# A change to a kernel

A Trainium2 kernel in Tile for eight cores. Each change is traced through the code before it is run; then its result is given, and at the end why.

## The inputs

From the reference program:

~~~python
D_MODEL = 2048
BATCH = 1
SEQ = 256
DEPTH = 2
N_A = DEPTH // 2
N_B = DEPTH - N_A
DIFF_HEADS = 16
DIFF_HEAD_DIM = D_MODEL // DIFF_HEADS // 2
DIFF_V_DIM = 2 * DIFF_HEAD_DIM
SB_HEADS = 16
SB_HEAD_DIM = D_MODEL // SB_HEADS
D_FF = -(-8 * D_MODEL // (3 * 256)) * 256
N_BUCKETS = 32
MAX_DISTANCE = 128
Q_BLOCK = 128
RMS_EPS = 1e-5
kernel_name = "yoco_diff_stickbreaking_trunk"
_drawn_inputs = setup_float32
def setup_float32(seed: int = 0) -> dict:
    key = jax.random.key(0)
    ks = jax.random.split(key, 20)
    D, F = D_MODEL, D_FF
    f32 = jnp.float32
    def w(k, shape, fan_in):
        return jax.random.normal(k, shape, f32) * (fan_in ** -0.5)
    def gain(k, shape):
        return 1.0 + 0.02 * jax.random.normal(k, shape, f32)
    return {
        "x": jax.random.normal(ks[0], (BATCH, SEQ, D), f32),
        "rel_bias": 0.5 * jax.random.normal(ks[1], (N_BUCKETS, DIFF_HEADS), f32),
        "attn_norm_g": gain(ks[2], (DEPTH, D)),
        "ffn_norm_g": gain(ks[3], (DEPTH, D)),
        "diff_w_qkv": w(ks[4], (N_A, D, 3 * D), D),
        "diff_w_o": w(ks[5], (N_A, D, D), D),
        "diff_lambda_q1": 0.1 * jax.random.normal(ks[6], (N_A, DIFF_HEAD_DIM), f32),
        "diff_lambda_k1": 0.1 * jax.random.normal(ks[7], (N_A, DIFF_HEAD_DIM), f32),
        "diff_lambda_q2": 0.1 * jax.random.normal(ks[8], (N_A, DIFF_HEAD_DIM), f32),
        "diff_lambda_k2": 0.1 * jax.random.normal(ks[9], (N_A, DIFF_HEAD_DIM), f32),
        "diff_subln_g": gain(ks[10], (N_A, DIFF_V_DIM)),
        "kv_norm_g": gain(ks[11], (D,)),
        "sb_w_kv": w(ks[12], (D, 2 * D), D),
        "sb_w_q": w(ks[13], (N_B, D, D), D),
        "sb_w_o": w(ks[14], (N_B, D, D), D),
        "ffn_w_gate": w(ks[15], (DEPTH, D, F), D),
        "ffn_w_up": w(ks[16], (DEPTH, D, F), D),
        "ffn_w_down": w(ks[17], (DEPTH, F, D), F),
        "final_norm_g": gain(ks[18], (D,)),
    }
def setup_float32(seed=0):
    import zlib
    import numpy as np
    out = dict(_drawn_inputs(seed))
    spreads = {}
    factors = {'ffn_norm_g': 3.427,
     'diff_lambda_q1': 2.866,
     'diff_lambda_k2': 8.0,
     'diff_subln_g': 3.328,
     'kv_norm_g': 18.65,
     'final_norm_g': 8.072}
    for name, (base, spread) in spreads.items():
        noise = np.random.default_rng([zlib.crc32(name.encode()), seed]).standard_normal(out[name].shape)
        drawn = base * np.exp(spread * noise) if base else spread * noise
        out[name] = __import__('jax').numpy.asarray(drawn.astype(out[name].dtype))
    for name, factor in factors.items():
        out[name] = (out[name] * factor).astype(out[name].dtype)
    return out
def setup_inputs():
    return {k: jnp.asarray(v).astype(jnp.bfloat16) for k, v in setup_float32(0).items()}
~~~

## The kernel

This version passes the check below. Parts that the changes do not touch are left out, as marked.

~~~python
import math
import ml_dtypes
import numpy as np
import concourse.bass as bass
from concourse import mybir
AF = mybir.ActivationFunctionType
OP = mybir.AluOpType
AX = mybir.AxisListType
F32 = mybir.dt.float32
BF = mybir.dt.bfloat16
FH = mybir.dt.float16
ET = mybir.EngineType
MESH = ("core_a", "core_b", "hbm")
GROUPS = [list(range(8))]
EPS = 1e-5
SC = 2.0 ** -5
BIG = -1.0e30
N_BUCKETS = 32
MAX_DISTANCE = 128
def input_shard_spec():
    col3 = (None, None, MESH)
# ... lines 22 to 28 stand in the diff
        "sb_w_o": col3,
        "ffn_w_gate": col3,
        "ffn_w_up": col3,
        "ffn_w_down": col3,
# ... lines 33 to 54 left out
def kernel(tc, ins, outs):
    nc = tc.nc
    x = ins["x"]
    out = outs[0]
    pid = nc.sync.partition_id()
    tabs = np.zeros((128, 3, 128), np.float32)
    tabs[:, 0, :] = np.eye(128)
    tabs[:, 1, :] = np.eye(128)[::-1]
    qi = np.arange(128)
    tabs[:, 2, :] = np.where(qi[None, :] < qi[:, None], 0.0, BIG)
# ... lines 65 to 71 stand in the diff
        if len(prev_dma) >= n:
            tc.add_manual_dep(
                d.ins,
                prev_dma[-n].ins.name,
                mybir.DependencyInfo(mybir.DependencyClass.Sync, mybir.DependencyReason.DATA),
                reason="bounded prefetch",
            )
        prev_dma.append(d)
        return d
    with (
        tc.tile_pool(name="const", bufs=1) as cp,
        tc.tile_pool(name="weights", bufs=1) as wp,
        tc.tile_pool(name="gather", bufs=1) as gp,
        tc.tile_pool(name="work", bufs=2) as kp,
        tc.tile_pool(name="dram", bufs=1, space=bass.MemoryType.DRAM) as dp,
        tc.tile_pool(name="psum", bufs=1, space=bass.MemoryType.PSUM) as pp,
        tc.manual_schedule(engines={ET.PE, ET.SP, ET.DVE, ET.Activation, ET.Pool}),
    ):
        og = [gp.tile([128, 8, 256], FH, name=f"og{t}") for t in range(2)]
# ... lines 91 to 119 stand in the diff
        bias_b = cp.tile([33, 384], BF, name="bias_b")
        nc.scalar.dma_start(out=bias_b[:], in_=bias_d[:])
# ... lines 122 to 212 stand in the diff
        for t in range(2):
            nc.gpsimd.memset(asx[t][:], 0.0)
        kT = cp.tile([128, 2, 256], FH, name="kT")
        vN = [cp.tile([128, 256], FH, name=f"vN{t}") for t in range(2)]
# ... lines 217 to 223 stand in the diff
            return pp.tile([128, 512], F32, name="mm", tag="mm", bufs=3)
        def tpt(dt, n):
            return pp.tile([128, n], dt, name="tp", tag="tp", bufs=2)
        def sct():
            return pp.tile([128, 512], F32, name="sc", tag="sc", bufs=2)
        def avt():
            return pp.tile([128, 256], F32, name="av", tag="av", bufs=1)
        def setup_small():
            ps = tpt(BF, 32)
# ... lines 233 to 254 stand in the diff
            nc.gpsimd.tensor_tensor(lp[:, 1, :], lamv[:, 2, :], lamv[:, 3, :], op=OP.mult)
            ls = cp.tile([128, 2], F32, name="ls")
            for i in range(2):
                nc.scalar.activation(lp[:, i, :], lp[:, i, :], AF.Copy, accum_out=ls[:, i:i + 1])
            le = cp.tile([128, 2], F32, name="le")
            nc.scalar.activation(le[:], ls[:], AF.Exp)
            lam_init = 0.8 - 0.6 * math.exp(-0.3 * 0)
            nc.gpsimd.tensor_tensor(nlam[:], le[:, 1:2], le[:, 0:1], op=OP.subtract)
            nc.gpsimd.tensor_scalar(nlam[:], nlam[:], -lam_init, None, op0=OP.add)
        def rsqrt(ss, eps, name, n=1):
            r = kp.tile([128, n], F32, name=f"r{name}", tag=f"r{name}")
            if eps is not None:
                nc.gpsimd.tensor_scalar(ss, ss, eps, None, op0=OP.add)
            nc.gpsimd.tensor_tensor(r[:], ss, mhalf[:, 0:n], op=OP.pow)
            return r
        def bcast(r, name):
            ps = tpt(F32, 128)
            nc.tensor.matmul(ps[:], lhsT=r[:, 0:1].to_broadcast([128, 128]), rhs=identf, start=True, stop=True)
            rbc = kp.tile([128, 128], F32, name=f"rbc{name}", tag="rbc", bufs=4)
            nc.scalar.copy(rbc[:], ps[:])
            return rbc
        def bc2(ap, n):
            return ap.unsqueeze(1).to_broadcast([ap.shape[0], n, ap.shape[1]])
        def pair(ap):
            return ap.rearrange("p (a b) -> p a b", a=2)
        class Link:
            def __init__(self, cc):
                self.cc, self.n = cc, 0
            def send(self, dst, src, pat="R p f -> S p R f"):
                sem = self.cc.sems[self.n]
                self.n += 1
                inc = self.cc.remote_dma_broadcast_einops(dst, src, remote_sem=sem, repeat=pat)
                self.cc.wait_inc(sem, inc, acquire=[dst])
        link = [None]
        def send(*a):
            link[0].send(*a)
        def proj_T(w, rhs_of, ps):
            for m in range(2):
                for j in range(16):
                    nc.tensor.matmul(
                        ps[:, m * 128:(m + 1) * 128],
                        lhsT=w[:, j, m * 128:(m + 1) * 128],
                        rhs=rhs_of(j),
                        start=j == 0,
                        stop=j == 15,
                    )
        def proj_N(w, lhs_of, ps):
            for j in range(16):
                nc.tensor.matmul(ps[:, 0:256], lhsT=lhs_of(j), rhs=w[:, j, :], start=j == 0, stop=j == 15)
        rx, rxb = [None, None], [None, None]
# ... lines 305 to 325 stand in the diff
            rx[t] = rsqrt(s1[:], None, f"x{t}")
        def resid():
            for t in range(2):
# ... lines 329 to 335 stand in the diff
            rxb[t] = bcast(rx[t], f"x{t}")
            nc.vector.tensor_tensor(
                kT[:, :, t * 128:(t + 1) * 128], pair(ps[:, 0:256]), bc2(rxb[t][:], 2), op=OP.mult
            )
        def q0(t):
            ps = mmt()
            proj_T(wqkv0[0], lambda j: xT[:, j, t * 128:(t + 1) * 128], ps)
            for s in range(2):
                P = slice(64 * s, 64 * s + 64)
                nc.vector.scalar_tensor_tensor(
                    qz[P, t, :, s, :], pair(ps[P, 0:256]), 0.125, bc2(rxb[t][P, :], 2), op0=OP.mult, op1=OP.mult
                )
        def v0(t):
            ps = mmt()
            proj_N(wqkv0[2], lambda j: xT[:, j, t * 128:(t + 1) * 128], ps)
            nc.scalar.activation(vN[t][:], ps[:, 0:256], AF.Copy, scale=rx[t][:])
        a_sb = [[None, None], [None, None]]
        pend = {}
        def scores0_a(t):
            n = 128 * (t + 1)
            vs, es = [], []
            for m in range(2):
                ps = sct()
                v = ps[:].rearrange("p (s k) -> p s k", s=2)[:, :, 0:n]
                vs.append(v)
                for s in range(2):
# ... lines 362 to 369 stand in the diff
                    nc.scalar.activation(
                        e[:, s, 0:n], v[:, s, :], AF.Exp, bias=nmx[:, s:s + 1], accum_out=sm[:, s:s + 1]
                    )
                es.append((e, sm))
# ... lines 374 to 390 stand in the diff
            for kb in range(t + 1):
                nc.tensor.transpose(
                    ps[:, kb * 128:(kb + 1) * 128], a_sb[t][m][:, kb * 128:(kb + 1) * 128], identh
                )
            nc.scalar.copy(aT[:, 0:t + 1, :], ps[:, 0:128 * (t + 1)].rearrange("p (a b) -> p a b", b=128))
            return aT
        def av0_a(t):
            aTs = [transpose_a(t, m) for m in range(2)]
            ps = avt()
            ss = kp.tile([128, 2], F32, name="sso")
            junk = kp.tile([128, 2, 128], BF, name="junko")
            for m in range(2):
                M = slice(m * 128, (m + 1) * 128)
                for kb in range(t + 1):
                    nc.tensor.matmul(
# ... lines 406 to 434 stand in the diff
            return sq
        def send_stat(t, i, sq):
            st = tpt(F32, 4)
            for c in range(2):
                nc.tensor.matmul(st[:, 0:1], lhsT=sq[:, c, :], rhs=onesb[:], start=c == 0, stop=c == 1)
            sm = kp.tile([128, 1], F32, name="stat", tag="stat", bufs=3)
            nc.scalar.copy(sm[:], st[:, 0:1])
            send(stats[t][:, i, :], sm[:], "R p o -> S p (R o)")
        def recv_r(hs, name):
            ss = kp.tile([128, 1], F32, name="ssr")
            j8 = kp.tile([128, 8], F32, name="j8")
            nc.scalar.activation(j8[:], hs, AF.Copy, bias=EPS / 8192.0, accum_out=ss[:])
# ... lines 447 to 470 stand in the diff
                        ps[:, i * 128:(i + 1) * 128], lhsT=sl[:, j], rhs=hcol(hg[t], j), start=j == 0, stop=j == 15
                    )
                if i in hooks:
                    hooks[i]()
                if pb == 0 and i == 2:
                    st["rbc"] = bcast(recv_r(stats[t][:, si, :], f"f{t}"), f"f{t}")
            rbc = st["rbc"]
            p3 = ps[:].rearrange("p (s b) -> p s b", b=128)
            def swiglu(items):
                v = []
                for g, u, dst, P, n, tg in items:
                    z = kp.tile([128, 2, 128], F32, name="z" + tg, tag="za")
                    th = kp.tile([128, 2, 128], F32, name="th" + tg, tag="tha")
                    uu = kp.tile([128, 2, 128], F32, name="uu" + tg, tag="uua")
                    v.append((z[0:P, 0:n, :], th[0:P, 0:n, :], uu[0:P, 0:n, :]))
                    nc.vector.tensor_tensor(v[-1][0], g, bc2(rbc[0:P, :], n), op=OP.mult)
                    nc.scalar.activation(v[-1][1], v[-1][0], AF.Tanh, scale=0.5)
                for (g, u, dst, P, n, tg), (zz, tt, uv) in zip(items, v):
                    ub = rbc[0:P, :] if P == 128 else rbc[64:128, :]
                    nc.vector.scalar_tensor_tensor(uv, u, 0.5 * SC, bc2(ub, n), op0=OP.mult, op1=OP.mult)
                for (g, u, dst, P, n, tg), (zz, tt, uv) in zip(items, v):
                    nc.vector.scalar_tensor_tensor(zz, tt, 1.0, zz, op0=OP.add, op1=OP.mult)
                for (g, u, dst, P, n, tg), (zz, tt, uv) in zip(items, v):
                    nc.vector.tensor_tensor(dst, zz, uv, op=OP.mult)
            pat = "R p i f -> S p R i f"
            if pb != 1:
                asend = kp.tile([128, 2, 128], FH, name="asend", tag="asend", bufs=2)
                swiglu([(p3[:, 0:2, :], p3[:, 2:4, :], asend[:], 128, 2, "a")])
                send(ag[t][pb][:], asend[:], pat)
            else:
# ... lines 501 to 503 left out
                    (p3[0:64, 2:3, :], p3[64:128, 2:3, :], asend[0:64, 1:2, :], 64, 1, "c"),
                ])
                send(ag[t][1][:], asend[:], pat)
# ... lines 507 to 524 stand in the diff
                        rhs=a,
                        start=k == 0,
                        stop=k == 43,
# ... lines 528 to 563 stand in the diff
            oms = []
            for m in range(2):
                ps = sct()
                nc.tensor.matmul(
                    ps[:, 0:n], lhsT=qT1[:, m, t * 128:(t + 1) * 128], rhs=kT1[:, m, 0:n], start=True, stop=False
                )
                nc.tensor.matmul(ps[:, n - 128:n], lhsT=identb, rhs=maskb, start=False, stop=True)
                om = kp.tile([128, 256], F32, name="om", tag="esm")
                nc.scalar.activation(om[:, 0:n], ps[:, 0:n], AF.Sigmoid, scale=-1.0)
                oms.append(om)
            for m in range(2):
                om = oms[m]
                cum = kp.tile([128, 257], F32, name="cum")
                nc.gpsimd.memset(cum[:, n:n + 1], 1.0)
                nc.vector.tensor_tensor_scan(
                    cum[:, 0:n][:, ::-1], om[:, 0:n][:, ::-1], zer[:, 0:n], 1.0, op0=OP.mult, op1=OP.add
                )
                a = kp.tile([128, 256], FH, name="a_sb", tag="a_sb", bufs=4)
                nc.vector.tensor_tensor(a[:, 0:n], cum[:, 1:n + 1], cum[:, 0:n], op=OP.subtract)
                a_sb[t][m] = a
        def av1(t):
            aTs = [transpose_a(t, m) for m in range(2)]
            ps = avt()
            for m in range(2):
                M = slice(m * 128, (m + 1) * 128)
                for kb in range(t + 1):
                    nc.tensor.matmul(
# ... lines 591 to 619 stand in the diff
            for i in range(2):
                R = slice(4 * i, 4 * i + 4)
                nc.vector.tensor_scalar_mul(of[:, R, :], fg[t][:, R, 0:128].bitcast(FH), r[:])
                nc.sync.dma_start(
# ... lines 624 to 704 stand in the diff
~~~

## The check

Each version is built for the chip and then run in the instruction-level simulator with its race detector on. The run must end, and the outputs must be finite and agree with the reference within bounds. A version can fail by a data race, a semaphore race, a deadlock, NaN or inf, wrong values, a read of memory that it has not written, or a refusal by the build. The simulator fills memory that was never written with NaN and refuses most reads of bytes that still belong to an earlier tile. Tile gives a tile its slot at its first write; tiles of one tag take their slots in the order in which the code first writes them, while other ready work may be reordered; a deadlock over slots is found when the kernel is built.

## Change 1, to the kernel above

~~~diff
--- before.py
+++ after.py
@@ -22,7 +22,6 @@
     return {
         "rel_bias": (None, MESH),
         "ffn_norm_g": (None, MESH),
-        "kv_norm_g": (MESH,),
         "final_norm_g": (MESH,),
         "diff_w_o": col3,
         "sb_w_q": col3,
@@ -65,7 +64,7 @@
     tabs_d = nc.inline_tensor(tabs.astype(ml_dtypes.bfloat16), name="tabs")
     bias_d = nc.inline_tensor(_bias_table().astype(ml_dtypes.bfloat16), name="bias_onehot")
     prev_dma = []
-    depth = [3]
+    depth = [4]
     def wload(dst, src):
         d = nc.sync.dma_start(out=dst, in_=src)
         n = depth[0]
@@ -91,29 +90,28 @@
         hg = [gp.tile([128, 8, 128], F32, name=f"hg{t}") for t in range(2)]
         stats = [gp.tile([128, 3, 8], F32, name=f"stats{t}") for t in range(2)]
         ag = [[gp.tile([128, 8, n, 128], FH, name=f"ag{i}{t}") for i, n in enumerate((2, 2, 2))] for t in range(2)]
-        kq = [gp.tile([128, 2, 8, 128], F32, name=f"kq{t}") for t in range(2)]
-        kvg = [kq[t][:, 0] for t in range(2)]
-        qg = [kq[t][:, 1] for t in range(2)]
-        flat = [kq[t][:].rearrange("p a r f -> p (a r f)") for t in range(2)]
-        fg = [flat[t][:, 0:1032].rearrange("p (r f) -> p r f", r=8) for t in range(2)]
+        fg = [gp.tile([128, 8, 129], F32, name=f"fg{t}") for t in range(2)]
+        kvg = [fg[t][:, :, 0:128] for t in range(2)]
         early = wp.tile([128, 5, 2048], BF, name="early", tag="wd")
         xn = [early[:, t] for t in range(2)]
         xT = early[:, 2:4].rearrange("p a n -> p (a n)").bitcast(FH).rearrange("p (j n) -> p j n", j=16)
         junk = early[:, 4]
-        shared = [b[:] for t in range(2) for b in (og[t], hg[t], stats[t], *ag[t], kq[t])]
+        shared = [b[:] for t in range(2) for b in (og[t], hg[t], stats[t], *ag[t], fg[t])]
         def load_xn(t):
             for hf in range(2):
                 C = slice(hf * 1024, hf * 1024 + 1024)
                 wload(xn[t][:, C], x[0, t * 128:(t + 1) * 128, C])
-        load_xn(0)
         tabs_b = cp.tile([128, 3, 128], BF, name="tabs_b")
         nc.scalar.dma_start(out=tabs_b[:], in_=tabs_d[:])
+        load_xn(0)
         grow = cp.tile([32, 128], BF, name="grow")
-        grow2 = cp.tile([32, 128], BF, name="grow2")
+        grow2 = cp.tile([64, 128], BF, name="grow2")
         rb = cp.tile([33, 2], BF, name="rb")
+        warm = cp.tile([128, 128], BF, name="warm")
+        nc.vector.memset(warm[:], 1.0)
         nc.vector.memset(rb[:], 1.0)
         nc.vector.memset(grow[:], 0.0)
-        nc.vector.memset(grow2[:], 0.0)
+        nc.gpsimd.memset(grow2[:], 0.0)
         ag_ = ins["attn_norm_g"]
         fg_ = ins["ffn_norm_g"]
         nc.scalar.dma_start(out=grow[0:16, :], in_=ag_[0].rearrange("(a b) -> a b", b=128))
@@ -122,91 +120,81 @@
         nc.scalar.dma_start(out=rb[0:32, :], in_=ins["rel_bias"][:, :])
         w_qkv = ins["diff_w_qkv"][0].rearrange("(j p) n -> p j n", p=128)
         wqkv0 = [wp.tile([128, 16, 256], BF, name=f"wqkv0_{i}") for i in range(3)]
+        def load_cols(w, src, off, n):
+            st = 16 // n
+            for q in range(n):
+                js = slice(q * st, (q + 1) * st)
+                wload(w[:, js, :], src[:, js, off])
         def load_qkv(i):
-            for hf in range(2):
-                js = slice(hf * 8, hf * 8 + 8)
-                wload(wqkv0[i][:, js, :], w_qkv[:, js, bass.ds(pid * 256 + 2048 * i, 256)])
+            load_cols(wqkv0[i], w_qkv, bass.ds(pid * 256 + 2048 * i, 256), 2)
         xs = cp.tile([128, 2, 256], BF, name="xs")
+        lamv = cp.tile([128, 4, 64], BF, name="lamv")
+        gfin = cp.tile([128, 256], BF, name="gfin")
         load_qkv(1)
-        load_xn(1)
         load_qkv(0)
         load_qkv(2)
-        nc.sync.dma_start(
-            out=xs[:],
-            in_=x[0].rearrange("(t p) n -> p t n", p=128)[:, :, bass.ds(pid * 256, 256)],
-        )
-        nc.sync.dma_start(
-            out=grow2[8:10, :],
-            in_=ag_[1:2, bass.ds(pid * 256, 256)].rearrange("o (a b) -> (o a) b", b=128),
-        )
-        lamv = cp.tile([128, 4, 64], BF, name="lamv")
-        gfin = cp.tile([128, 256], BF, name="gfin")
+        load_xn(1)
+        wload(xs[:], x[0].rearrange("(t p) n -> p t n", p=128)[:, :, bass.ds(pid * 256, 256)])
         for i, n in enumerate(("q1", "k1", "q2", "k2")):
             nc.gpsimd.dma_start(out=lamv[:, i, :], in_=ins[f"diff_lambda_{n}"][:, :].to_broadcast([128, 64]))
         def late_loads():
-            nc.gpsimd.dma_start(out=grow2[0:2, :], in_=fg_[0].rearrange("(a b) -> a b", b=128))
-            nc.gpsimd.dma_start(out=grow2[2:4, :], in_=fg_[1].rearrange("(a b) -> a b", b=128))
-            nc.gpsimd.dma_start(out=grow2[4:6, :], in_=ins["kv_norm_g"][:].rearrange("(a b) -> a b", b=128))
-            nc.gpsimd.dma_start(out=grow2[6:7, :], in_=ins["diff_subln_g"][:, :])
+            rows = lambda ap: ap.rearrange("(a b) -> a b", b=128)
+            nc.gpsimd.dma_start(out=grow2[0:2, :], in_=rows(fg_[0]))
+            nc.gpsimd.dma_start(out=grow2[2:4, :], in_=rows(fg_[1]))
+            nc.gpsimd.dma_start(out=grow2[4:5, :], in_=ins["diff_subln_g"][:, :])
+            nc.gpsimd.dma_start(out=grow2[5:21, :], in_=rows(ins["kv_norm_g"][:]))
+            nc.gpsimd.dma_start(out=grow2[21:37, :], in_=rows(ag_[1]))
             nc.gpsimd.dma_start(
                 out=gfin[:], in_=ins["final_norm_g"][:].rearrange("(a b) -> a b", a=1).to_broadcast([128, 256])
             )
+        full = slice(0, 256)
         def load_o(src, name, tag):
             w = wp.tile([128, 16, 256], BF, name=name, tag=tag)
-            s = src[0].rearrange("(j p) n -> p j n", p=128)
-            for hf in range(2):
-                js = slice(hf * 8, hf * 8 + 8)
-                wload(w[:, js, :], s[:, js, :])
+            load_cols(w, src[0].rearrange("(j p) n -> p j n", p=128), full, 4)
             return w
+        wg1 = wp.tile([128, 16, 768], BF, name="wg1")
+        wg2 = wp.tile([128, 16, 640], BF, name="wg2")
         def load_gu(layer):
             g = ins["ffn_w_gate"][layer].rearrange("(j p) n -> p j n", p=128)
             u = ins["ffn_w_up"][layer].rearrange("(j p) n -> p j n", p=128)
-            ws = []
-            for nm, lo, hi, nq in (("a", 0, 384, 4), ("m", 640, 704, 1), ("b", 384, 640, 2)):
-                w = wp.tile([128, 16, 2, hi - lo], BF, name=f"wgu{nm}{layer}", tag=f"wgu{nm}")
-                for q in range(nq):
-                    js = slice(q * 16 // nq, (q + 1) * 16 // nq)
-                    wload(w[:, js, 0, :], g[:, js, lo:hi])
-                    wload(w[:, js, 1, :], u[:, js, lo:hi])
-                ws.append(w)
-            return ws
+            for w, d0, src, lo, hi, n in (
+                (wg1, 0, g, 0, 320, 4),
+                (wg2, 0, u, 0, 256, 4),
+                (wg2, 256, g, 320, 704, 8),
+                (wg1, 320, u, 256, 704, 8),
+            ):
+                load_cols(w[:, :, d0:d0 + hi - lo], src, slice(lo, hi), n)
         def load_down(layer):
-            w = wp.tile([128, 8, 5, 256], BF, name=f"wd{layer}", tag="wd")
-            wx = wp.tile([128, 4, 256], BF, name=f"wdx{layer}", tag="wdx")
             d = ins["ffn_w_down"][layer].rearrange("(r f) n -> r f n", r=8)
             for r in range(8):
-                wload(w[:, r], d[r, 0:640, :].rearrange("(i p) n -> p i n", p=128))
+                wload(wd[:, r, 0:2], d[r, 0:256, :].rearrange("(i p) n -> p i n", p=128))
+                wload(wd[:, r, 2:5], d[r, 320:704, :].rearrange("(i p) n -> p i n", p=128))
             dx = ins["ffn_w_down"][layer].rearrange("(s e f) n -> e f s n", e=2, f=704)
             for e in range(2):
-                wload(wx[e * 64:(e + 1) * 64], dx[e, 640:704])
-            return w, wx
+                wload(wdx[e * 64:(e + 1) * 64], dx[e, 256:320])
         wo0 = load_o(ins["diff_w_o"], "wo0", "wo0")
-        wgu0 = load_gu(0)
-        depth[0] = 2
+        load_gu(0)
         def load_l1():
             w_kv = ins["sb_w_kv"][:, :].rearrange("(j p) n -> p j n", p=128)
             wk1 = wp.tile([128, 16, 256], BF, name="wk1", tag="wqkv0_1")
             wv1 = wp.tile([128, 16, 256], BF, name="wv1", tag="wqkv0_2")
-            wk = lambda w, off: [
-                wload(w[:, 8 * hf:8 * hf + 8, :], w_kv[:, 8 * hf:8 * hf + 8, bass.ds(pid * 256 + off, 256)])
-                for hf in range(2)
-            ]
-            wk(wk1, 0)
+            load_cols(wk1, w_kv, bass.ds(pid * 256, 256), 4)
             wq1 = load_o(ins["sb_w_q"], "wq1", "wqkv0_0")
-            wk(wv1, 2048)
+            load_cols(wv1, w_kv, bass.ds(pid * 256 + 2048, 256), 4)
             return wk1, wv1, wq1
         identb, flipb, maskb = tabs_b[:, 0, :], tabs_b[:, 1, :], tabs_b[:, 2, :]
         identf_t = cp.tile([128, 128], F32, name="identf")
         identf = identf_t[:]
+        idsc = cp.tile([128, 128], F32, name="idsc")
         identh_t = cp.tile([128, 128], FH, name="identh")
         identh = identh_t[:]
         onesb = cp.tile([128, 1], BF, name="onesb")
         nc.vector.memset(onesb[:], 1.0)
-        mhalf = cp.tile([128, 2], F32, name="mhalf")
+        mhalf = cp.tile([128, 4], F32, name="mhalf")
         nc.vector.memset(mhalf[:], -0.5)
         zer = cp.tile([128, 256], F32, name="zer")
         nc.gpsimd.memset(zer[:], 0.0)
-        resT = cp.tile([128, 2, 256], F32, name="resT")
+        hv, sq, rgs = [None, None], [None, None], [None, None]
         qz = cp.tile([128, 2, 2, 2, 128], FH, name="qz")
         nc.gpsimd.memset(qz[:], 0.0)
         asx = [cp.tile([128, 2, 128], FH, name=f"asx{t}") for t in range(2)]
@@ -217,7 +205,7 @@
         kT1 = cp.tile([128, 2, 256], FH, name="kT1")
         qT1 = cp.tile([128, 2, 256], FH, name="qT1")
         vN1 = [cp.tile([128, 256], FH, name=f"vN1{t}") for t in range(2)]
-        gcol = cp.tile([128, 32], F32, name="gcol")
+        gcol = cp.tile([128, 64], F32, name="gcol")
         hank = cp.tile([128, 2, 256], BF, name="hank")
         nlam = cp.tile([128, 1], F32, name="nlam")
         def mmt():
@@ -233,22 +221,26 @@
             nc.tensor.transpose(ps[:], grow[:], identb[0:32, 0:32])
             nc.vector.tensor_scalar_mul(gcol[:, 0:16], ps[:, 0:16], SC)
         def setup_g2():
-            ps = tpt(BF, 32)
-            nc.tensor.transpose(ps[:], grow2[:], identb[0:32, 0:32])
-            nc.vector.tensor_scalar_mul(gcol[:, 16:26], ps[:, 0:10], SC)
-            nc.vector.tensor_scalar_mul(gcol[:, 22:23], gcol[:, 22:23], 0.8 / SC)
-        scr = dp.tile([2, 384], BF, name="scr")
+            ps = tpt(BF, 64)
+            nc.tensor.transpose(ps[:], grow2[:], identb[0:64, 0:64])
+            nc.scalar.activation(gcol[:, 16:20], ps[:, 0:4], AF.Copy, scale=SC)
+            nc.scalar.activation(gcol[:, 20:21], ps[:, 4:5], AF.Copy, scale=0.8)
+            nc.scalar.copy(gcol[:, 21:53], ps[:, 5:37])
         def setup_bias():
             ps = mmt()
             nc.tensor.matmul(ps[0:2, 0:384], lhsT=rb[:], rhs=bias_b[:], start=True, stop=True)
             cb = cp.tile([2, 384], BF, name="cb")
             nc.vector.tensor_copy(cb[:], ps[0:2, 0:384])
+            scr = dp.tile([2, 384], BF, name="scr")
             nc.gpsimd.dma_start(out=scr[:], in_=cb[:])
-        def setup_hank():
             for m in range(2):
                 row = scr[m:m + 1, 0:256]
                 src = bass.AP(tensor=row.tensor, offset=row.offset, ap=[[1, 128], [1, 256]])
                 nc.gpsimd.dma_start(out=hank[:, m, :], in_=src)
+        def warmup(n):
+            ps = sct()
+            for _ in range(n):
+                nc.tensor.matmul(ps[:, 0:128], lhsT=warm[:], rhs=warm[:], start=True, stop=True)
         def setup_lam():
             lp = cp.tile([128, 2, 64], F32, name="lp")
             nc.gpsimd.tensor_tensor(lp[:, 0, :], lamv[:, 0, :], lamv[:, 1, :], op=OP.mult)
@@ -305,21 +297,34 @@
         def xpose(t):
             T = slice(t * 128, (t + 1) * 128)
             ss = kp.tile([128, 2], F32, name="ssx")
-            for hf in range(2):
-                C = slice(hf * 1024, hf * 1024 + 1024)
-                nc.scalar.activation(
-                    junk[:, C], xn[t][:, C], AF.Square, scale=2048.0 ** -0.5 / 32.0, accum_out=ss[:, hf:hf + 1]
-                )
+            sc = 2048.0 ** -0.5 / 32.0
+            if t == 0:
+                for hf in range(2):
+                    C = slice(hf * 1024, hf * 1024 + 1024)
+                    nc.scalar.activation(junk[:, C], xn[t][:, C], AF.Square, scale=sc, accum_out=ss[:, hf:hf + 1])
             for q in range(4):
                 ps = tpt(BF, 512)
                 for i in range(4):
                     j = q * 4 + i
                     nc.tensor.transpose(ps[:, i * 128:(i + 1) * 128], xn[t][:, j * 128:(j + 1) * 128], identb)
-                nc.vector.tensor_tensor(
-                    xT[:, q * 4:q * 4 + 4, T],
-                    ps[:].rearrange("p (a b) -> p a b", a=4),
-                    gcol[:, q * 4:q * 4 + 4].unsqueeze(2).to_broadcast([128, 4, 128]),
-                    op=OP.mult,
+                if t == 0 or q % 2 == 0:
+                    nc.vector.tensor_tensor(
+                        xT[:, q * 4:q * 4 + 4, T],
+                        ps[:].rearrange("p (a b) -> p a b", a=4),
+                        gcol[:, q * 4:q * 4 + 4].unsqueeze(2).to_broadcast([128, 4, 128]),
+                        op=OP.mult,
+                    )
+                else:
+                    for i in range(4):
+                        j = q * 4 + i
+                        nc.scalar.activation(
+                            xT[:, j, T], ps[:, i * 128:(i + 1) * 128], AF.Copy, scale=gcol[:, j:j + 1]
+                        )
+            if t == 1:
+                nc.scalar.activation(junk[:, 0:1024], xn[t][:, 0:1024], AF.Square, scale=sc, accum_out=ss[:, 0:1])
+                nc.vector.tensor_tensor_reduce(
+                    junk[:, 1024:2048], xn[t][:, 1024:2048], xn[t][:, 1024:2048], sc * sc, 0.0,
+                    OP.mult, OP.add, ss[:, 1:2],
                 )
             s1 = kp.tile([128, 1], F32, name="ssx1")
             nc.gpsimd.tensor_scalar(s1[:], ss[:, 0:1], ss[:, 1:2], EPS / 1024.0, op0=OP.add, op1=OP.add)
@@ -329,7 +334,13 @@
                 ps = tpt(BF, 256)
                 for c in range(2):
                     nc.tensor.transpose(ps[:, c * 128:(c + 1) * 128], xs[:, t, c * 128:(c + 1) * 128], identb)
-                nc.scalar.copy(resT[:, :, t * 128:(t + 1) * 128], pair(ps[:]))
+                hv[t] = kp.tile([128, 2, 128], F32, name=f"hTx{t}", tag=f"hT{t}", bufs=2)
+                nc.scalar.copy(hv[t][:], pair(ps[:]))
+        def gained(t, g0):
+            rg = kp.tile([128, 2, 128], F32, name=f"rg{t}", tag=f"rg{t}", bufs=1)
+            for c in range(2):
+                nc.scalar.activation(rg[:, c, :], hv[t][:, c, :], AF.Copy, scale=gcol[:, g0 + c:g0 + c + 1])
+            rgs[t] = rg
         def k0(t):
             ps = mmt()
             proj_T(wqkv0[1], lambda j: xT[:, j, t * 128:(t + 1) * 128], ps)
@@ -362,8 +373,7 @@
                     nc.tensor.matmul(v[:, s, :], lhsT=flipb, rhs=hank[:, m, 256 - n:256], start=True, stop=False)
                     nc.tensor.matmul(v[:, s, :], lhsT=qz[:, t, m, s, :], rhs=kT[:, m, 0:n], start=False, stop=True)
                 nmx = kp.tile([128, 2], F32, name="nmx")
-                nc.vector.reduce_max(nmx[:], v, axis=AX.X)
-                nc.vector.tensor_scalar_mul(nmx[:], nmx[:], -1.0)
+                nc.vector.reduce_max(nmx[:], v, axis=AX.X, negate=True)
                 e = kp.tile([128, 2, 256], F32, name="esm")
                 sm = kp.tile([128, 2], F32, name="sm")
                 for s in range(2):
@@ -374,17 +384,23 @@
             pend["s", t] = es
         def scores0_b(t):
             n = 128 * (t + 1)
+            es = kp.tile([128, 2], F32, name="eps_s")
             for m in range(2):
                 e, sm = pend["s", t][m]
                 rs = kp.tile([128, 2], F32, name="rs")
-                nc.vector.reciprocal(rs[:], sm[:])
-                nc.vector.tensor_mul(rs[:, 1:2], rs[:, 1:2], nlam[:])
-                nc.vector.tensor_scalar_mul(e[:, 1, 0:n], e[:, 1, 0:n], rs[:, 1:2])
+                nc.vector.reciprocal(rs[:, 0:1], sm[:, 1:2])
+                nc.vector.scalar_tensor_tensor(
+                    rs[:, 1:2], rs[:, 0:1], sm[:, 0:1], nlam[:], op0=OP.mult, op1=OP.mult
+                )
                 a = kp.tile([128, 256], FH, name="a_sb", tag="a_sb", bufs=4)
                 nc.vector.scalar_tensor_tensor(
-                    a[:, 0:n], e[:, 0, 0:n], rs[:, 0:1], e[:, 1, 0:n], op0=OP.mult, op1=OP.add
+                    a[:, 0:n], e[:, 1, 0:n], rs[:, 1:2], e[:, 0, 0:n], op0=OP.mult, op1=OP.add
+                )
+                nc.gpsimd.tensor_scalar(
+                    es[:, m:m + 1], sm[:, 0:1], sm[:, 0:1], EPS, op0=OP.mult, op1=OP.mult
                 )
                 a_sb[t][m] = a
+            pend["e", t] = es
         def transpose_a(t, m):
             aT = kp.tile([128, 2, 128], FH, name="aT", tag="aT", bufs=3)
             ps = tpt(FH, 256)
@@ -406,29 +422,19 @@
                         ps[:, M], lhsT=aTs[m][:, kb, :], rhs=vN[kb][:, M], start=kb == 0, stop=kb == t
                     )
                 nc.scalar.activation(junk[:, m, :], ps[:, M], AF.Square, scale=128.0 ** -0.5, accum_out=ss[:, m:m + 1])
-            r = rsqrt(ss[:], EPS, f"o{t}", n=2)
+            nc.gpsimd.tensor_tensor(ss[:], ss[:], pend["e", t][:], op=OP.add)
+            pend["o", t] = (ps, rsqrt(ss[:], None, f"o{t}", n=2))
+        def av0_b(t):
+            ps, r = pend["o", t]
             on = kp.tile([128, 256], FH, name="on")
+            pt = tpt(FH, 256)
             for m in range(2):
                 M = slice(m * 128, (m + 1) * 128)
                 nc.vector.tensor_scalar_mul(on[:, M], ps[:, M], r[:, m:m + 1])
-            pend["o", t] = on
-        def av0_b(t):
-            on = pend["o", t]
-            pt = tpt(FH, 256)
-            for m in range(2):
-                M = slice(m * 128, (m + 1) * 128)
                 nc.tensor.transpose(pt[:, M], on[:, M], identh)
             osend = kp.tile([128, 256], FH, name="osend", tag="osend")
-            nc.vector.tensor_scalar_mul(osend[:], pt[:], gcol[:, 22:23])
+            nc.vector.tensor_scalar_mul(osend[:], pt[:], gcol[:, 20:21])
             send(og[t][:], osend[:])
-        def scale_h(hT, g0, name):
-            msg_w = kp.tile([128, 128], F32, name=f"msg{name}", tag=f"msg{name}")
-            msg = msg_w[:].bitcast(FH)
-            for c in range(2):
-                nc.vector.tensor_scalar_mul(
-                    msg[:, c * 128:(c + 1) * 128], hT[:, c, :], gcol[:, g0 + c:g0 + c + 1]
-                )
-            return msg_w
         def square_h(hT):
             sq = kp.tile([128, 2, 128], BF, name="sq")
             nc.scalar.activation(sq[:], hT[:], AF.Square, scale=2048.0 ** -0.5 / 32.0)
@@ -447,24 +453,31 @@
             return rsqrt(ss[:], None, name)
         def hcol(g, j):
             return g[:, j // 2, (j % 2) * 64:(j % 2) * 64 + 64].bitcast(FH)
-        def oproj(t, w, res, g0, name):
+        def new_msg(t):
+            m = kp.tile([128, 128], F32, name=f"msg{t}", tag=f"msg{t}")
+            return m, m[:].bitcast(FH)
+        def oproj(t, w, g0, name):
             ps = mmt()
             proj_T(w, lambda j: og[t][:, j // 2, (j % 2) * 128:(j % 2) * 128 + 128], ps)
+            mw, msg = new_msg(t)
+            for c in range(2):
+                C = slice(c * 128, (c + 1) * 128)
+                nc.vector.scalar_tensor_tensor(
+                    msg[:, C], ps[:, C], gcol[:, g0 + c:g0 + c + 1], rgs[t][:, c, :], op0=OP.mult, op1=OP.add
+                )
+            send(hg[t][:], mw[:])
             hT = kp.tile([128, 2, 128], F32, name=f"hT{name}", tag=f"hT{t}", bufs=2)
-            nc.vector.tensor_tensor(hT[:], pair(ps[:, 0:256]), res, op=OP.add)
-            msg = scale_h(hT, g0, "h")
-            sq = square_h(hT)
-            send(hg[t][:], msg[:])
-            return hT, sq
-        def ffn_in(t, si, ws, pb, st, hooks={}):
-            wa, wm, wb = ws
+            nc.vector.tensor_tensor(hT[:], pair(ps[:, 0:256]), hv[t][:], op=OP.add)
+            hv[t] = hT
+            sq[t] = square_h(hT)
+        def ffn_in(t, si, pb, st, hooks={}):
             ps = mmt()
             if pb == 0:
-                slots = [wa[:, :, gu, i * 128:(i + 1) * 128] for gu in range(2) for i in range(2)]
+                slots = [wg1[:, :, 0:128], wg1[:, :, 128:256], wg2[:, :, 0:128], wg2[:, :, 128:256]]
             elif pb == 1:
-                slots = [wa[:, :, 0, 256:384], wa[:, :, 1, 256:384], wm[:].rearrange("p j a b -> p j (a b)")]
+                slots = [wg2[:, :, 256:384], wg1[:, :, 384:512], wg1[:, :, 256:384]]
             else:
-                slots = [wb[:, :, gu, i * 128:(i + 1) * 128] for gu in range(2) for i in range(2)]
+                slots = [wg2[:, :, 384:512], wg2[:, :, 512:640], wg1[:, :, 512:640], wg1[:, :, 640:768]]
             for i, sl in enumerate(slots):
                 for j in range(16):
                     nc.tensor.matmul(
@@ -507,18 +520,22 @@
         def tail_shift(t):
             v = ag[t][1][:, :, 1, :].rearrange("p (s e) f -> p s e f", e=2)
             nc.vector.tensor_copy(v[64:128, :, 0, :], v[0:64, :, 1, :])
-        def act_tiles(t, w, wx):
+        def act_tiles(t):
             for pb, lst in ((0, (0, 1)), (1, (2,)), (2, (3, 4))):
                 for r in range(8):
                     for n, i in enumerate(lst):
-                        yield ag[t][pb][:, r, n, :], w[:, r, i, :]
+                        yield ag[t][pb][:, r, n, :], wd[:, r, i, :]
                 if pb == 1:
                     for s in range(4):
-                        yield ag[t][1][:, 2 * s, 1, :], wx[:, s, :]
-        def down_T(t, w, wx, hT, name, hook=None):
+                        yield ag[t][1][:, 2 * s, 1, :], wdx[:, s, :]
+        def scaled(t):
+            hs = kp.tile([128, 256], F32, name=f"hs{t}", tag=f"rg{t}", bufs=1)
+            nc.scalar.activation(hs[:], hv[t][:].rearrange("p a b -> p (a b)"), AF.Copy, scale=SC)
+            rgs[t] = hs
+        def down_T(t, name, hook=None):
             ps = mmt()
             for c in range(2):
-                for k, (a, ww) in enumerate(act_tiles(t, w, wx)):
+                for k, (a, ww) in enumerate(act_tiles(t)):
                     nc.tensor.matmul(
                         ps[:, c * 128:(c + 1) * 128],
                         lhsT=ww[:, c * 128:(c + 1) * 128],
@@ -528,36 +545,42 @@
                     )
                 if c == 0 and hook:
                     hook()
+            mw, msg = new_msg(t)
+            nc.vector.tensor_tensor(msg, ps[:, 0:256], rgs[t][:], op=OP.add)
+            send(kvg[t], mw[:])
             h2 = kp.tile([128, 2, 128], F32, name=f"hT{name}", tag=f"hT{t}", bufs=2)
             nc.vector.scalar_tensor_tensor(
-                h2[:], pair(ps[:, 0:256]), 1.0 / SC, hT[:], op0=OP.mult, op1=OP.add
+                h2[:], pair(ps[:, 0:256]), 1.0 / SC, hv[t][:], op0=OP.mult, op1=OP.add
             )
-            mk = scale_h(h2, 20, "h")
-            send(kvg[t], mk[:])
-            mq = scale_h(h2, 24, "q")
-            send(qg[t], mq[:])
-            return h2, square_h(h2)
+            hv[t] = h2
+            sq[t] = square_h(h2)
+        def gain_w(w, g0, js):
+            for j in js:
+                if j % 2:
+                    nc.vector.tensor_scalar_mul(w[:, j, :].bitcast(FH), w[:, j, :], gcol[:, g0 + j:g0 + j + 1])
+                else:
+                    nc.scalar.activation(
+                        w[:, j, :].bitcast(FH), w[:, j, :], AF.Copy, scale=gcol[:, g0 + j:g0 + j + 1]
+                    )
         st1 = [{}, {}]
-        def k1(t, hook=None):
+        def k1_mm(t):
+            st1[t]["k"] = mmt()
+            proj_T(wk1.bitcast(FH), lambda j: hcol(kvg[t], j), st1[t]["k"])
+        def q1_mm(t):
+            st1[t]["q"] = mmt()
+            proj_T(wq1.bitcast(FH), lambda j: hcol(kvg[t], j), st1[t]["q"])
+        def kq1_out(t):
             T = slice(t * 128, (t + 1) * 128)
-            ps = mmt()
-            proj_T(wk1, lambda j: hcol(kvg[t], j), ps)
-            if hook:
-                hook()
             r = recv_r(stats[t][:, 1, :], f"a{t}")
             st1[t]["r"] = r
-            st1[t]["rbc"] = bcast(r, f"a{t}")
-            nc.vector.tensor_tensor(kT1[:, :, T], pair(ps[:, 0:256]), bc2(st1[t]["rbc"][:], 2), op=OP.mult)
-        def q1(t):
-            T = slice(t * 128, (t + 1) * 128)
-            ps = mmt()
-            proj_T(wq1, lambda j: hcol(qg[t], j), ps)
+            rbc = bcast(r, f"a{t}")
+            nc.vector.tensor_tensor(kT1[:, :, T], pair(st1[t]["k"][:, 0:256]), bc2(rbc[:], 2), op=OP.mult)
             nc.vector.scalar_tensor_tensor(
-                qT1[:, :, T], pair(ps[:, 0:256]), 128 ** -0.5, bc2(st1[t]["rbc"][:], 2), op0=OP.mult, op1=OP.mult
+                qT1[:, :, T], pair(st1[t]["q"][:, 0:256]), 128 ** -0.5, bc2(rbc[:], 2), op0=OP.mult, op1=OP.mult
             )
         def v1(t):
             ps = mmt()
-            proj_N(wv1, lambda j: hcol(kvg[t], j), ps)
+            proj_N(wv1.bitcast(FH), lambda j: hcol(kvg[t], j), ps)
             nc.scalar.activation(vN1[t][:], ps[:, 0:256], AF.Copy, scale=st1[t]["r"][:])
         def scores1(t):
             n = 128 * (t + 1)
@@ -591,29 +614,24 @@
                         ps[:, M], lhsT=vN1[kb][:, M], rhs=aTs[m][:, kb, :], start=kb == 0, stop=kb == t
                     )
             osend = kp.tile([128, 256], FH, name="osend", tag="osend")
-            nc.vector.tensor_copy(osend[:], ps[:])
+            nc.scalar.copy(osend[:], ps[:])
             send(og[t][:], osend[:])
-        def h_natural(hT, name):
-            ps = tpt(F32, 256)
+        def down_final(t):
+            ps = mmt()
             for c in range(2):
-                nc.tensor.transpose(ps[:, c * 128:(c + 1) * 128], hT[:, c, :], identf)
-            hn = kp.tile([128, 256], F32, name="hnat")
-            nc.scalar.copy(hn[:], ps[:])
-            return hn
-        def down_final(t, w, wx, hn):
-            ps = mmt()
-            for k, (a, ww) in enumerate(act_tiles(t, w, wx)):
-                nc.tensor.matmul(ps[:, 0:256], lhsT=a, rhs=ww, start=k == 0, stop=k == 43)
-            h4 = kp.tile([128, 256], F32, name="h4", tag="za")
-            nc.vector.scalar_tensor_tensor(h4[:], ps[:, 0:256], 1.0 / SC, hn[:], op0=OP.mult, op1=OP.add)
+                nc.tensor.matmul(
+                    ps[:, c * 128:(c + 1) * 128], lhsT=hv[t][:, c, :], rhs=idsc[:], start=True, stop=False
+                )
+            for k, (a, ww) in enumerate(act_tiles(t)):
+                nc.tensor.matmul(ps[:, 0:256], lhsT=a, rhs=ww, start=False, stop=k == 43)
             msg_w = kp.tile([128, 129], F32, name="msgf", tag="msgf")
             msg = msg_w[:].bitcast(FH)
             junk = kp.tile([128, 256], BF, name="junkf", tag="tha")
             nc.scalar.activation(
-                junk[:], h4[:], AF.Square, scale=2048.0 ** -0.5 / 32.0, accum_out=msg_w[:, 128:129]
+                junk[:], ps[:, 0:256], AF.Square, scale=2048.0 ** -0.5 / 32.0 / SC, accum_out=msg_w[:, 128:129]
             )
-            nc.vector.scalar_tensor_tensor(msg[:, 0:256], h4[:], SC, gfin[:], op0=OP.mult, op1=OP.mult)
-            send(fg[t], msg_w[:])
+            nc.vector.tensor_tensor(msg[:, 0:256], ps[:, 0:256], gfin[:], op=OP.mult)
+            send(fg[t][:], msg_w[:])
         def finish(t):
             r = recv_r(fg[t][:, :, 128:129].rearrange("p r o -> p (r o)"), f"z{t}")
             of = og[t][:].bitcast(BF)
@@ -624,81 +642,89 @@
                     out=out[0, t * 128:(t + 1) * 128, i * 1024:(i + 1) * 1024].rearrange("p (r f) -> p r f", r=4),
                     in_=of[:, R, :],
                 )
-        with tc.collective(replica_groups=GROUPS, shared_outs=shared, sems=32) as cc:
+        with tc.collective(replica_groups=GROUPS, shared_outs=shared, sems=30) as cc:
             link[0] = Link(cc)
-            hv, sq = [None, None], [None, None]
-            def res0(t):
-                return resT[:, :, t * 128:(t + 1) * 128]
+            warmup(26)
             setup_small()
             xpose(0)
             setup_bias()
-            nc.vector.tensor_copy(identf, identb)
-            nc.vector.tensor_copy(identh, identb)
+            nc.gpsimd.tensor_copy(identf, identb)
+            nc.gpsimd.tensor_copy(identh, identb)
+            nc.gpsimd.tensor_scalar(idsc[:], identb, SC, None, op0=OP.mult)
             k0(0)
-            setup_hank()
             late_loads()
-            xpose(1)
+            setup_lam()
             q0(0)
-            setup_lam()
             scores0_a(0)
             scores0_b(0)
             v0(0)
             av0_a(0)
+            xpose(1)
+            av0_b(0)
             k0(1)
             setup_g2()
-            av0_b(0)
             q0(1)
             resid()
+            gained(0, 16)
             scores0_a(1)
-            hv[0], sq[0] = oproj(0, wo0, res0(0), 16, "a1")
+            oproj(0, wo0, 16, "a1")
             scores0_b(1)
             v0(1)
-            wd0, wdx0 = load_down(0)
             wk1, wv1, wq1 = load_l1()
+            wd = wp.tile([128, 8, 5, 256], BF, name="wd", tag="wd")
+            wdx = wp.tile([128, 4, 256], BF, name="wdx")
+            load_down(0)
             send_stat(0, 0, sq[0])
+            gained(1, 16)
             av0_a(1)
             st = [{}, {}]
-            def oproj_mid(t, w, res, g0, name):
-                hv[t], sq[t] = oproj(t, w, res, g0, name)
-            ffn_in(0, 0, wgu0, 0, st[0], {0: lambda: av0_b(1)})
-            ffn_in(0, 0, wgu0, 1, st[0], {0: lambda: oproj_mid(1, wo0, res0(1), 16, "b1")})
+            ffn_in(0, 0, 0, st[0], {0: lambda: av0_b(1)})
+            ffn_in(0, 0, 1, st[0], {0: lambda: oproj(1, wo0, 16, "b1")})
             wo1 = load_o(ins["sb_w_o"], "wo1", "wo0")
             send_stat(1, 0, sq[1])
-            ffn_in(0, 0, wgu0, 2, st[0])
-            ffn_in(1, 0, wgu0, 0, st[1])
-            ffn_in(1, 0, wgu0, 1, st[1])
+            ffn_in(0, 0, 2, st[0])
+            scaled(0)
+            scaled(1)
+            ffn_in(1, 0, 0, st[1])
+            gain_w(wk1, 21, range(0, 16))
+            ffn_in(1, 0, 1, st[1])
             tail_shift(0)
-            ffn_in(1, 0, wgu0, 2, st[1])
-            wgu1 = load_gu(1)
-            hv[0], sq[0] = down_T(0, wd0, wdx0, hv[0], "a2")
+            gain_w(wq1, 37, range(0, 16))
+            ffn_in(1, 0, 2, st[1])
+            load_gu(1)
+            gain_w(wv1, 21, range(0, 16))
+            down_T(0, "a2")
             tail_shift(1)
-            hv[1], sq[1] = down_T(1, wd0, wdx0, hv[1], "b2", lambda: send_stat(0, 1, sq[0]))
-            wd1, wdx1 = load_down(1)
-            k1(0, lambda: send_stat(1, 1, sq[1]))
-            q1(0)
+            nc.scalar.activation(mhalf[:, 2:3], mhalf[:, 0:1], AF.Sigmoid)
+            down_T(1, "b2", lambda: send_stat(0, 1, sq[0]))
+            load_down(1)
+            gained(0, 18)
+            k1_mm(0)
+            send_stat(1, 1, sq[1])
+            q1_mm(0)
+            kq1_out(0)
+            v1(0)
             scores1(0)
-            v1(0)
+            k1_mm(1)
+            gained(1, 18)
             av1(0)
-            k1(1)
-            q1(1)
-            hv[0], sq[0] = oproj(0, wo1, hv[0][:], 18, "a3")
+            q1_mm(1)
+            kq1_out(1)
+            v1(1)
             scores1(1)
-            send_stat(0, 2, sq[0])
-            v1(1)
+            oproj(0, wo1, 18, "a3")
             av1(1)
             st = [{}, {}]
-            ffn_in(0, 2, wgu1, 0, st[0])
-            ffn_in(0, 2, wgu1, 1, st[0], {0: lambda: oproj_mid(1, wo1, hv[1][:], 18, "b3")})
+            ffn_in(0, 2, 0, st[0], {0: lambda: send_stat(0, 2, sq[0])})
+            ffn_in(0, 2, 1, st[0], {0: lambda: oproj(1, wo1, 18, "b3")})
             send_stat(1, 2, sq[1])
-            ffn_in(0, 2, wgu1, 2, st[0])
-            hn = [h_natural(hv[0], "a"), None]
-            ffn_in(1, 2, wgu1, 0, st[1])
-            ffn_in(1, 2, wgu1, 1, st[1])
+            ffn_in(0, 2, 2, st[0])
+            ffn_in(1, 2, 0, st[1])
+            ffn_in(1, 2, 1, st[1])
             tail_shift(0)
-            ffn_in(1, 2, wgu1, 2, st[1])
-            hn[1] = h_natural(hv[1], "b")
-            down_final(0, wd1, wdx1, hn[0])
+            ffn_in(1, 2, 2, st[1])
+            down_final(0)
             tail_shift(1)
-            down_final(1, wd1, wdx1, hn[1])
+            down_final(1)
             finish(0)
             finish(1)
~~~

### Trace

1. The hunks in order.
- Spec: `kv_norm_g` is no longer sharded. `depth` goes from 3 (later 2) to 4.
- Buffers: `fg` is its own tile [128,8,129]; `kvg` is a slice of it; `qg` is gone.
- Loads: `load_xn` and the qkv loads are reordered, `grow2` becomes [64,128], and `warm` is new. `wg1`, `wg2`, `wd`, `wdx` each serve both layers. `gcol` is 64 wide; `idsc` is new.
- Setup: `setup_g2` writes other `gcol` columns, and `warmup` uses tag `sc`.
- Compute: `xpose` is split over DVE and ACT. `hv` and `rg{t}` replace `resT`. Attention normalisation is deferred. `oproj`, `down_T` and `down_final` form messages from PSUM, and `gain_w` rewrites weights in place.
- Main sequence: `sems=30`, and many calls move, among them `xpose(1)`, `av0_b(0)`, `send_stat` and the k1/q1 calls.

2. Are 30 semaphores enough? The sends are og 2, hg 2, stats 2, ag 6, kvg 2, stats 2, og 2, hg 2, stats 2, ag 6 and fg 2. That is 30, and `self.n` ends at 30.

3. Do the sharding and rows of `grow2` fit? `kv_norm_g` without an entry is whole, so `rows` gives 16 rows for 5:21; `ag_[1]` gives 16 for 21:37. Rows 37..63 stay zero from the memset. The transpose uses `identb[0:64, 0:64]` into [128,64]. `gcol[:, 21:53]` takes ps 5..36, so kv gains are columns 21..36 and layer-1 gains 37..52, as `gain_w(wk1, 21, ...)` and `gain_w(wq1, 37, ...)` expect.

4. Can a peer's final `fg[t]` write hit a local read of `kvg[t]`? The last local reader is `v1(t)` on PE. The peer's `down_final` needs this core's layer-1 `ag`, produced by matmuls after `v1(t)`. The Trainium skill says that matmuls start and complete in program order, so the local reads end before the data that lets the peer proceed.

5. Slots. PSUM takes 3+2+2+1 = 8 banks, as before. `k1_mm(0)` and `q1_mm(0)` hold two of three `mm` slots until `kq1_out(0)`. Tag `rg0` with one buffer runs gained, oproj, scaled, down_T, gained, oproj, each write after the earlier reader. `scaled(1)` follows the hook that runs `oproj(1, wo0, ...)`. Tag `hT0` has two buffers for x, a1, a2, a3, and each new tile displaces one whose readers have been issued. `av` holds one tile: `av0_a(0)` to `av0_b(0)`, then `av0_a(1)` after it. No cycle appears in this order.

6. Weights. `wd` takes the bytes of `early` (20,480 bytes per partition in both). `load_down(0)` is issued after `v0(1)`, the last use of `xT`. `load_gu(1)` follows `ffn_in(1, 0, 2, ...)`, and `load_down(1)` follows `down_T(1, ...)`. The tile dependencies order these rewrites behind the reads.

7. Deferred normalisation. `a` is now s0 times the old value, with `rs[:,1]` = nlam*s0/s1. The mean square grows by s0², and `es` = EPS*s0² is added, so the quotient is unchanged. `nlam` comes from `setup_lam()`, issued before `scores0_b(0)`. The scaling holds.

8. Who writes each `gcol` column before its first read? `setup_small` writes `gcol[:, 0:16]`, used by both `xpose` calls. The only writer of column 20 is `nc.scalar.activation(gcol[:, 20:21], ps[:, 4:5], AF.Copy, scale=0.8)` in `setup_g2`. The tile is created by `gcol = cp.tile([128, 64], F32, name="gcol")`, and the printed code around it contains no memset of it.
The readers: `av0_b` has `nc.vector.tensor_scalar_mul(osend[:], pt[:], gcol[:, 20:21])`. The new sequence is `av0_a(0)`, `xpose(1)`, `av0_b(0)`, `k0(1)`, `setup_g2()`. The old one was `k0(1)`, `setup_g2()`, `av0_b(0)`. So the first call of `av0_b` now reads column 20 before the code writes it.

9. Could Tile still put the write first? The dependency is taken from code order: the read precedes the write, so the ACT write becomes a write-after-read that must wait for the DVE read. `manual_schedule` also names all five engines. The writer is on ACT and the reader on DVE, but the tracked dependency points the wrong way for correctness. No line closes this. All 128 partitions of column 20 are unwritten, so NaN enters the scalar operand and spoils `osend` for tile 0, which `send(og[t][:], osend[:])` carries to every core. The later reads of columns 16, 18, 21 and 37 come after `setup_g2()` and are sound.

10. `down_final` and its bits. For c = 0 the matmul on `idsc` writes columns 0:128 with `start=True`; for c = 1 it writes 128:256 of the same bank with `start=True`. The Trainium skill states on PSUM that such a first matmul clears the written-bits of the whole 2 KiB bank over the quadrants it writes, not only of its own columns. The second start therefore clears columns 0:128. The first activation matmul has `start=False` over 0:256: it overwrites columns 0:128 and adds in 128:256. Half the residual is lost. This is a second fault, but it lies in the last layer. `proj_T` uses the same pattern safely because group 0 is complete before group 1 starts.

11. Remaining operands. `gain_w` writes fp16 over bf16 at the same bytes and width, so each element replaces itself. `tensor_tensor_reduce`, `negate=True` and `.bitcast` on a tile object are new builder calls whose signatures are not shown; the Trainium skill does not say, so nothing rests on them. GpSimd's new inputs (`identb`, `sm`, `pend["e", t]`) are all in SBUF. `mhalf[:, 2:3]` is a dummy target, and `rsqrt` reads only columns 0:2. `warmup` writes an `sc` tile that nobody reads, from `warm`, which was memset first.

12. Ranking. The read of `gcol[:, 20:21]` before its writer is certain on every schedule and occurs in the first attention block. The cleared bits in `down_final` come much later. The NaN that would follow is a consequence of the unwritten read. The forecast is that the version fails by reading memory never written.

Verdict before the run: it reads memory that it has not written, or goes out of bounds (chance of passing: 3 in 100).

### Result

The version read memory that it had not written, or went out of bounds.

~~~text
concourse.bass_interp.WorkerFailure: Worker process crashed during simulation: 1 (exit code 1), 2 (exit code 1), 3 (exit code 1), 4 (exit code 1), 5 (exit code 1), 6 (exit code 1), 7 (exit code 1), 8 (exit code 1)
Worker 1 raised RuntimeError: Attempt to read data for sbuf tensor gcol_218 (id: 52) accessed memory that's uninitialized
(The other workers' errors are in this exception's `raised`, and on stderr.)
~~~

## Trying a fix

Step 8 found it: worker 1's `gcol_218` (id 52) is `gcol`, whose column 20 `av0_b(0)` reads before `setup_g2()`. Putting `setup_g2()` first supplies it. The patch also cures step 10's bit clearing in `down_final` by adding the residual after the activation matmuls.

~~~diff
--- before.py
+++ after.py
@@ -619,10 +619,10 @@
         def down_final(t):
             ps = mmt()
+            for k, (a, ww) in enumerate(act_tiles(t)):
+                nc.tensor.matmul(ps[:, 0:256], lhsT=a, rhs=ww, start=k == 0, stop=False)
             for c in range(2):
                 nc.tensor.matmul(
-                    ps[:, c * 128:(c + 1) * 128], lhsT=hv[t][:, c, :], rhs=idsc[:], start=True, stop=False
-                )
-            for k, (a, ww) in enumerate(act_tiles(t)):
-                nc.tensor.matmul(ps[:, 0:256], lhsT=a, rhs=ww, start=False, stop=k == 43)
+                    ps[:, c * 128:(c + 1) * 128], lhsT=hv[t][:, c, :], rhs=idsc[:], start=False, stop=c == 1
+                )
             msg_w = kp.tile([128, 129], F32, name="msgf", tag="msgf")
             msg = msg_w[:].bitcast(FH)
@@ -661,7 +661,7 @@
             av0_a(0)
             xpose(1)
+            setup_g2()
             av0_b(0)
             k0(1)
-            setup_g2()
             q0(1)
             resid()
~~~

Column 20 is written before its first reader, and `late_loads()` already precedes `setup_g2()`. In `down_final` one start covers all 256 columns, so both residual halves add onto set bits. Slot counts and the 30 sends are unchanged; one `tp` tile is only taken earlier. The remaining risk is a later fault that the crash hid, such as the semantics of `tensor_tensor_reduce` or a race over `fg`, which seems the smaller chance. Chance of passing: 80 in 100.

The patched version passed the check.

The run confirms both hunks together. It did not test either alone, and the patched version was not run on a chip. The patch cures the unwritten read by moving one call; `av0_b(0)` could also have gone after `setup_g2()`, with `k0(1)` first as before the change. The `down_final` hunk gives up issuing the residual matmuls before the activation matmuls; all else that the change set out to do stays.

## Why change 1 failed

Tile derives its dependencies from the order of the code, so a write that stands after a read can only be made to wait for it, never to feed it. Before the change `setup_g2()` stood ahead of `av0_b(0)` and wrote the same gain into column 22; that protected the read.

The second fault, in `down_final`, has its rule in the Trainium skill's page on PSUM: a starting matmul clears the written-bits of its whole bank over the quadrants it writes, so an open sum in other columns is overwritten by its next matmul.

A chip would be harmed (not run): the read takes whatever SBUF holds as the per-partition gain, and the wrong `osend` goes to all cores.

The trace in hindsight. The forecast was right, and step 8 decided it. Step 9 says "NaN enters the scalar operand"; the run shows the read itself refused, so no NaN travelled. Step 5's "Tag `rg0` with one buffer runs gained, oproj, scaled, down_T, gained, oproj" recounts correctly, as do the 30 sends of step 2 and columns 21 to 36 and 37 to 52 of step 3. Step 10's second fault, `start=True` for both column halves in one bank, is in the code. The failing run stopped before it could show, and the patched version no longer has it, so no run tested it alone. Step 11's builder calls, left open, are settled: the version built, and the patched version passed with them.

To carry over. When a setup helper and its consumers are reordered in a Tile sequence, find for every column of a shared constants tile that is read a writer, and check that its call stands before the first reading call, because the order of the code fixes the dependency.
